# A change to a kernel

A Trainium2 kernel in raw Bass. Each change is traced through the code before it is run; then its result is given, and at the end why.

## The inputs

From the reference program:

~~~python
D_MODEL = 1024
BATCH = 1
SEQ = 512
DEPTH = 2
CTX_LEN = 256
GRID_W = 64
N_MOD = 6
RMS_EPS = 1e-6
NEG_INF = -1e30
D_POOL = D_MODEL // 2
POOL_WINDOWS = (2, 4, 8, 16)
D_POOL_GROUP = D_POOL // len(POOL_WINDOWS)
NA_HEAD_DIM = 64
D_NA = D_MODEL - D_POOL
NA_HEADS = D_NA // NA_HEAD_DIM
WIN_R = 8
WIN_C = 16
D_IN_EVEN = D_POOL + 3 * D_NA
RW_HEAD = 64
RW_HEADS = D_MODEL // RW_HEAD
DECAY_LORA = 64
AAA_LORA = 64
GATE_LORA = 128
GN_EPS = 64e-5
D_FF = 4 * D_MODEL
MEM_LEN = 256
HEAD_DIM = 64
N_CONV_GROUPS = 6
CONV_CH = N_CONV_GROUPS * HEAD_DIM
CONV_WIDTH = 31
N_Q_HEADS = 6
N_KV_HEADS = 2
SWA_Q = N_Q_HEADS * HEAD_DIM
SWA_KV = N_KV_HEADS * HEAD_DIM
WINDOW = 128
BLOCK = 128
N_MEM_HEADS = 4
MEM_W = N_MEM_HEADS * HEAD_DIM
D_MIX = CONV_CH + SWA_Q + MEM_W
D_IN = 2 * CONV_CH + SWA_Q + 2 * SWA_KV + MEM_W
D_FF_2 = 2816
ROPE_THETA = 10000.0
EPS = 1e-6
_drawn_inputs = setup_inputs
def setup_inputs(seed=0):
    out = dict(first_inputs(seed))
    for name, value in second_inputs(seed + 1).items():
        if name != "x":
            out[name + "_2"] = value
    return out
def setup_inputs(seed=0):
    import zlib
    import numpy as np
    out = dict(_drawn_inputs(seed))
    spreads = {}
    factors = {'ev_rpb': 8.0,
     'rw_w1': 8.0,
     'rw_w2': 8.0,
     'rw_a0': 3.79,
     'rw_a1': 4.809,
     'rw_a2': 4.802,
     'rw_kk': 3.08,
     'rw_lnb': 8.0,
     'ffn1_norm_2': 4.893,
     'mix_norm_2': 4.823,
     'conv_b_2': 2.883,
     'conv_ln_g_2': 4.988,
     'conv_ln_b_2': 5.543,
     'swa_q_norm_2': 8.0,
     'swa_k_norm_2': 8.0,
     'swa_sinks_2': 50.472,
     'mem_norm_2': 8.0,
     'mem_q_norm_2': 8.0,
     'mem_k_norm_2': 8.0,
     'ffn2_norm_2': 5.398}
    for name, (base, spread) in spreads.items():
        noise = np.random.default_rng([zlib.crc32(name.encode()), seed]).standard_normal(out[name].shape)
        drawn = base * np.exp(spread * noise) if base else spread * noise
        out[name] = jnp.asarray(drawn.astype(out[name].dtype))
    for name, factor in factors.items():
        out[name] = (out[name] * factor).astype(out[name].dtype)
    return out
~~~

## The kernel

This version passes the check below. Parts that the changes do not touch are left out, as marked.

~~~python
from collections import defaultdict
from contextlib import ExitStack
import numpy as np
import concourse.bass as bass
from concourse import mybir
P = 128
D = 1024
KD = D // P
LAT = 512
CTX = 256
TOK = LAT + CTX
FF1 = 4096
# ... lines 13 to 20 left out
UNIT = KD * TOK
PANEL = KD * COLS
POOL_WINDOWS = (2, 4, 8, 16)
TAPS = 31
# ... lines 25 to 41 left out
def pack_panels(a):
# ... lines 43 to 48 left out
    def add_cols(w, lo=0, hi=None):
        for c in range(lo, w.shape[1] if hi is None else hi, COLS):
            add(w[:, c:c + COLS])
    def add_mlp(w1, w2, beside=None):
        for step, (kind, g) in enumerate(mlp_steps(len(FF1_GROUPS))):
            if beside is not None and step in MOD_STEPS:
# ... lines 55 to 100 left out
def vector_parts():
# ... lines 102 to 113 left out
    for l in range(2):
        for name in ("ffn1_norm", "mix_norm", "mem_norm", "ffn2_norm", "final_norm"):
            yield f"{name}{l}", KD
        for name in ("conv_b", "conv_ln_g", "conv_ln_b"):
            yield f"{name}{l}", 3
        yield f"conv_w{l}", 3 * TAPS
# ... lines 120 to 126 left out
def pack_vectors(a):
# ... lines 128 to 143 left out
    for l in range(2):
        for name in ("ffn1_norm", "mix_norm", "mem_norm", "ffn2_norm", "final_norm", "conv_b", "conv_ln_g", "conv_ln_b"):
            put(f"{name}{l}", a[f"{name}_2"][l])
        put(f"conv_w{l}", a["conv_w_2"][l].reshape(TAPS, 3, P).transpose(1, 0, 2))
# ... lines 148 to 200 left out
def build_program(nc, panels, vecs, consts, x_in, c_in, mem_in, pool_w, bias, pos, window_in, out, x_save):
    npanels = panels.shape[0]
    with ExitStack() as ctx:
# ... lines 204 to 206 left out
        def sem(name):
            if name not in sems:
                sems[name] = ctx.enter_context(nc.semaphore(name))
            return sems[name]
# ... lines 211 to 220 left out
        stat = sb("stat", [P, 16])
        reset = sb("reset", [P, TOK])
        ps = ctx.enter_context(nc.psum_tensor("ps", [P, 8, 512], F32))
        def area(at, *shape):
            n = int(np.prod(shape))
            flat = arena[:, at:at + n]
            if len(shape) == 1:
                return flat
            names = " ".join("abcd"[:len(shape)])
            return flat.rearrange(f"p ({names}) -> p {names}", **{"abcd"[i]: s for i, s in enumerate(shape)})
        X0, H0, Y0, W0 = 0, UNIT, 2 * UNIT, 3 * UNIT
        RING0 = 5 * UNIT
        X, H, Y = (area(o, KD, TOK) for o in (X0, H0, Y0))
        ring = [area(RING0 + s * PANEL, KD, COLS) for s in range(RING)]
        hidden1 = [area(W0 + s * UNIT, KD, TOK) for s in range(2)]
        hidden2 = [area(W0 + s * KD * LAT, KD, LAT) for s in range(2)]
        Z = area(W0, KD, TOK)
        qT = area(W0, 4, TOK)
        kT = area(W0 + 4 * TOK, 4, TOK)
        vN = area(W0 + 8 * TOK, TOK // P, 512)
        pool_buf = [area(W0 + 12 * TOK + i * 792, 792) for i in range(3)]
        pool_wb = area(W0 + 12 * TOK + 3 * 792, 4, P)
        probs = area(H0, 3, TOK)
        probsT = area(H0 + 3 * TOK, 2, TOK)
        bias_sb = area(H0 + 5 * TOK, 2, 1024)
        B0 = W0
        q2 = area(B0, 6, LAT)
        mk2 = area(B0 + 6 * LAT, 2, CTX)
        v2 = area(B0 + 7 * LAT, 4, P)
        mv2 = area(B0 + 8 * LAT, 2, 256)
        conv_in = area(B0 + 9 * LAT, 3, TAPS - 1 + LAT)
        conv_y = area(B0 + 9 * LAT + 3 * (TAPS - 1 + LAT), 3, LAT)
        rope = area(W0 + 2 * KD * LAT, 2, LAT)
        rope_tmp = area(W0 + 2 * KD * LAT + 2 * LAT, 2, LAT)
        pos_i = area(W0 + 2 * KD * LAT + 4 * LAT, LAT)
        window = area(W0 + 2 * KD * LAT + 5 * LAT, 2 * P)
        sig = square[:, :, 0:LAT]
        def vcol(name, c=0, n=1):
            return vec[:, VEC_AT[name] + c:VEC_AT[name] + c + n]
        def ccol(name, c=0, n=1):
            return const[:, CONST_AT[name] + c:CONST_AT[name] + c + n]
        ident = ccol("ident", 0, P)
        head_ones = ccol("head_ones", 0, P)
        rotate = ccol("rotate", 0, P)
        SEG2 = ((0, 384), (384, TOK))
        SEG1 = ((0, LAT),)
        SEGM = ((LAT, TOK),)
        def norm_banks(lo, hi):
            return [(a, b, bank) for a, b, bank in ((lo, min(hi, LAT), 4), (max(lo, LAT), hi, 5)) if b > a]
        def norm_psum(lo, hi):
            flat = ps[:, 4:6, :].rearrange("p a b -> p (a b)")
            return flat[:, lo:hi]
        def even_units():
            units = []
            for h in range(8):
                base, ch = C * (h % 2), h // 2
                for qt in range(TOK // P):
                    lat = qt < LAT // P
                    lo = 0 if lat else LAT
                    units.append(dict(
                        q=qT[base:base + C, ch, qt * P:(qt + 1) * P],
                        keys=[kT[base:base + C, ch, a:b] for a, b in ([(0, LAT)] if lat else []) + [(LAT, TOK)]],
                        bias=bias_sb[:, h % 2, (7 - 2 * qt) * 64:(7 - 2 * qt) * 64 + LAT] if lat else None,
                        bias_head=h, width=TOK - lo, sink=None,
                        values=[vN[:, t, h * C:(h + 1) * C] for t in range(lo // P, TOK // P)],
                        base=base, dest=Y[base:base + C, 4 + ch, qt * P:(qt + 1) * P]))
            return units
        def conformer_units(l):
            units = []
            for i in range(6):
                base, ch = C * (i % 2), i // 2
                for qb in range(LAT // P):
                    lo = max(0, qb - 1)
                    n = (qb + 1 - lo) * P
                    units.append(dict(
                        q=q2[base:base + C, ch, qb * P:(qb + 1) * P],
                        keys=[q2[base:base + C, 3, lo * P:(qb + 1) * P]],
                        bias=window[:, 2 * P - n:2 * P], bias_head=None, width=n,
                        sink=vcol(f"sinks{l}", Q_ORDER[i]),
                        values=[v2[:, t, (i % 2) * C:(i % 2 + 1) * C] for t in range(lo, qb + 1)],
                        base=base, dest=Y[base:base + C, 3 + ch, qb * P:(qb + 1) * P]))
            for h in range(4):
                base, ch = C * (h % 2), h // 2
                for qb in range(LAT // P):
                    units.append(dict(
                        q=q2[base:base + C, 4 + ch, qb * P:(qb + 1) * P],
                        keys=[mk2[base:base + C, ch, :]], bias=None, bias_head=None, width=CTX, sink=None,
# ... lines 308 to 313 stand in the diff
        def turned_ps(width):
            return ps[:, 4:6, :].rearrange("p a b -> p (a b)")[:, 0:width]
        XX, MIX = Y, area(W0, KD, TOK)
        K = area(W0 + UNIT, KD, TOK)
        V = area(X0, CHUNKS, PAIRS, C)
        R = area(H0, KD, LAT)
        decay_in, a_in = area(H0 + KD * LAT, TOK), area(H0 + KD * LAT + TOK, TOK)
        gate_in = area(H0 + KD * LAT + 2 * TOK, LAT)
        LORA_SLOT = 3
        lora2 = area(RING0 + LORA_SLOT * PANEL, 3, D)
        k_sum = area(RING0 + LORA_SLOT * PANEL + 3 * D, LAT)
        y_pair = area(RING0 + LORA_SLOT * PANEL + 3 * D + LAT, LAT)
        state = sb("state", [P, 2, C])
        omka = sb("omka", [P, KD])
        w0_neg = sb("w0_neg", [P, 2, C])
        state_dec = sb("state_dec", [P, 2, C])
        chunk_decay = sb("chunk_decay", [P, 2, CHUNKS])
        WORK = ((Y0, 2 * UNIT), (RING0, 3 * PANEL))
        BLOCK = CHUNKS * C
        SET = 8 * BLOCK + 2 * LAT
        sets = []
        for o, _ in WORK:
            sets.append(dict(
                kr=area(o, CHUNKS, 2, C), bkn=area(o + 2 * BLOCK, CHUNKS, 2 * C),
                uv=area(o + 4 * BLOCK, CHUNKS, 2, C),
                bv=area(o + 6 * BLOCK, CHUNKS, C), xt=area(o + 7 * BLOCK, CHUNKS, C),
                gram=area(o + 8 * BLOCK, LAT // C, 2, C)))
        bk = area(Y0 + SET, CHUNKS, 2, C)
        couple = area(RING0 + SET, 2, CHUNKS, C)
        spare = [area(o + SET + 2 * BLOCK + k * TOK, TOK) for o, _ in WORK for k in range(4)]
        f_kk, f_a, f_inc, f_inv, f_kd = spare[0:5]
        chunked = lambda f: f.rearrange("p (c t) -> p c t", t=C)
        f_x, f_am, f_y1 = (chunked(f) for f in spare[5:8])
# ... lines 347 to 372 left out
                k = 0
                for slot, b in SLOTS:
                    if t < JOBS and b == 0:
                        e["features"](t, slot)
                    if 0 <= t - 1 < JOBS:
                        e["prepare"](t - 1, slot, b)
                    if 0 <= t - 2 and slot > 2 and k < 3 * CHUNKS:
                        e[("state_in", "solve", "state_out")[k % 3]](t - 2, k // 3)
                        k += 1
                assert t < 2 or k == 3 * CHUNKS
                if t >= 3 and t % 2 == 1:
                    e["readout"]((t - 3) // 2)
        def model(e):
            e["load"]()
            e["norm_mod"](0, 0)
            e["mod"](0, 0, 4)
            e["gains"](0, 0)
            e["even_in"]()
            e["gains"](0, 1)
            e["attention"](even_units(), None)
            e["project"](2, SEG2, Y, Z, "attn")
            e["post"](Z, 0, 1)
            e["norm_mod"](0, 2)
            e["mlp"](SEG2, True)
            e["post"](Y, 0, 3)
            e["gains"](1, 0)
            e["gains"](1, 1)
            e["norm_mod"](1, 0)
            e["odd_in"]()
            job_steps(e)
            e["odd_out"]()
            e["project"](2, SEG1, R, Z, "odd")
            e["post"](Z, 1, 1)
# ... lines 406 to 414 stand in the diff
                e["norm_vec"](0, LAT, "mix_norm", l, X)
                e["mix_in"](l)
                e["attention"](conformer_units(l), l)
                e["conv"](l)
                e["project"](2, SEG1, Y, None, "attn")
                e["norm_vec"](0, LAT, "ffn2_norm", l, X)
                e["swiglu"]()
                e["half_step"]()
                e["norm_vec"](0, LAT, "final_norm", l, X)
            e["store"]()
        block = ctx.enter_context(nc.Block())
        def counting():
            n = defaultdict(int)
            def more(name, k=1):
                n[name] += k
                return n[name]
            def one(name):
                n[name] += 1
                return 1
            return n, more, one
        @block.sync
        def _(sp):
            n, more, one = counting()
            ends = []
            def load_panel(tiles, width=PANEL):
                p = len(ends)
                if p >= RING:
                    if ends[p - RING] > 0:
                        sp.wait_ge(sem("tile_done"), ends[p - RING])
                sp.dma_start(arena[:, RING0 + (p % RING) * PANEL:RING0 + (p % RING) * PANEL + width],
                             panels[p, :, 0:width]).then_inc(sem(f"panel{p % RING}"), 16)
                n["tile"] += tiles
                ends.append(n["tile"])
# ... lines 448 to 460 left out
            def even_in():
                for j, tiles in enumerate((8, 8, 8, TOK // P)):
# ... lines 463 to 465 left out
            def project(count, segs, src, dest, ready):
                for _ in range(count):
                    load_panel(4 * len(segs))
            def mlp(segs, beside):
                for step, _ in enumerate(mlp_steps(len(FF1_GROUPS))):
# ... lines 471 to 478 left out
                            load_panel(4)
                    else:
                        for _ in range(2):
                            load_panel(4, FF2_GROUPS[g] * COLS)
            def odd_in():
                load_panel(5)
                for _ in range(2):
                    load_panel(8)
                for _ in range(2):
                    load_panel(CHUNKS)
                load_panel(0, 3 * D)
                for _ in range(2):
                    load_panel(4)
            def odd_out():
                if PAIRS > 0:
                    sp.wait_ge(sem("r_out"), PAIRS)
            def mix_in(l):
                for tiles in (4, 4, 4, 4, LAT // P):
                    load_panel(tiles)
            def store():
                if 10 * KD > 0:
                    sp.wait_ge(sem("x_chunk"), 10 * KD)
                sp.dma_start(out, X[:, :, 0:LAT]).then_inc(sem("stored"), 16)
                sp.wait_ge(sem("stored"), 16)
            skip = lambda *a: None
            model(dict(load=load, mod=mod, gains=skip, norm_mod=skip, even_in=even_in, attention=skip, project=project,
                       post=skip, mlp=mlp, odd_in=odd_in, features=skip, prepare=skip, state_in=skip, solve=skip, state_out=skip,
                       readout=skip, odd_out=odd_out, tables=skip, norm_vec=skip, swiglu=swiglu, half_step=skip,
                       mix_in=mix_in, conv=skip, store=store))
            assert len(ends) == npanels
        @block.gpsimd
        def _(pool):
            n, more, one = counting()
# ... lines 512 to 518 stand in the diff
                    if h is not None and h not in heads:
                        heads.append(h)
                        if len(heads) == 1:
                            if n["tile"] > 0:
                                pool.wait_ge(sem("tile_free"), n["tile"])
                        if len(heads) > 2:
                            if u - TOK // P > 0:
                                pool.wait_ge(sem("scored"), u - TOK // P)
                        pool.dma_start(bias_sb[:, h % 2, :], bias[h]).then_inc(sem(f"bias{h % 2}"), 16)
            def even_in():
                n["tile"] += 24 + TOK // P + 8 + 2 * 8
            def mod(i, lo, hi):
                n["tile"] += 2 * (hi - lo)
            def odd_in():
                if 2 * KD > 0:
                    pool.wait_ge(sem("x_chunk"), 2 * KD)
                pool.dma_start(x_save, X[:, :, 0:LAT]).then_inc(sem("x_saved"), 16)
            def half(h):
                return slice(C * h, C * h + C)
            def mask_couplings(j, level, dest, chunks):
                upper = "level_t" if j % 2 == 0 else "level"
                for h in range(2):
                    d = dest[half(h), chunks]
                    m = ccol(upper, C * level, C)[half(h), :].unsqueeze(1).broadcast_to(list(d.shape))
                    ins = pool.tensor_tensor(d, couple[half(h), h, chunks, :], m, ALU.mult)
                ins.then_inc(sem("masked"), one("masked"))
            def prepare(j, i, b):
                p, d = divmod(j, 2)
                if i == 0:
                    uv = sets[d]["uv"]
                    pool.wait_ge(sem("decayed"), more("decayed"))
                    for h, lo in ((0, C), (1, 0)):
                        ins = pool.tensor_copy(uv[lo:lo + C, :, h, :], V[lo:lo + C, :, p, :])
                    ins.then_inc(sem("values"), one("values"))
# ... lines 553 to 570 left out
            def tables():
# ... lines 572 to 576 left out
            model(dict(load=load, mod=mod, gains=skip, norm_mod=skip, even_in=even_in, attention=attention, project=skip,
                       post=skip, mlp=skip, odd_in=odd_in, features=skip, prepare=prepare, state_in=skip, solve=skip, state_out=skip,
                       readout=skip, odd_out=odd_out, tables=tables, norm_vec=skip, swiglu=skip, half_step=skip,
                       mix_in=skip, conv=skip, store=skip))
        @block.tensor
        def _(pe):
# ... lines 583 to 599 left out
            def columns(w, ms, src, segs, nk=KD, ready=None):
                for m in ms:
                    for a, b in segs:
                        accumulate(tile()[:, 0:b - a], lambda k: w[:, k, m * P:(m + 1) * P],
                                   lambda k: src[:, k, a:b], nk, ready)
                        ready = None
            def rows(w, lo, width, src, tok, cols, ready=None):
                for t in tok:
                    accumulate(tile()[:, 0:width], lambda k: src[:, k, t * P:(t + 1) * P],
                               lambda k: w[:, k, cols:cols + width], KD, ready)
                    ready = None
            def sums(lhs, count, lo, hi, src="square"):
# ... lines 612 to 614 left out
                for c in range(count):
                    if src == "square":
                        pe.wait_ge(sem("square"), more("square"))
                    for a, b, bank in norm_banks(lo, hi):
                        right = square[:, n["sq"] % 2, a - lo:b - lo] if src == "square" else conv_y[:, c, :]
                        ins = pe.matmul(ps[:, bank, 0:b - a], lhs, right, start=(c == 0), stop=(c == count - 1))
                    n["sq"] += src == "square"
# ... lines 622 to 642 left out
            def norm_vec(lo, hi, name, l, src):
                sums(ones[:, :], KD, lo, hi)
                n["source"] = "h_dve"
            def post(src, i, which):
# ... lines 647 to 662 left out
            def attention(units, l):
# ... lines 664 to 667 left out
                if n["unit"] > 0:
                    pe.wait_ge(sem("roped"), more("roped"))
# ... lines 670 to 702 left out
            def project(count, segs, src, dest, ready):
                if ready == "attn":
                    if n["unit"] > 0:
                        pe.wait_ge(sem("attended"), n["unit"])
                    if dest is None:
                        pe.wait_ge(sem("convolved"), more("convolved"))
                for _ in range(count):
                    columns(panel(), range(4), src, segs)
            def mlp(segs, beside):
                ready = "h_act"
                ends = {}
                for step, (kind, g) in enumerate(mlp_steps(len(FF1_GROUPS))):
# ... lines 715 to 784 left out
            def prepare(j, i, b):
                p, d = divmod(j, 2)
                S = sets[d]
                if 1 <= i <= GRAMS:
# ... lines 789 to 800 left out
                    for n_c, c in enumerate(pair):
# ... lines 802 to 807 left out
                    for n_c, c in enumerate(pair):
# ... lines 809 to 811 left out
                    for n_c, c in enumerate(pair):
# ... lines 813 to 942 left out
            model(dict(load=load, mod=mod, gains=skip, norm_mod=norm_mod, even_in=even_in, attention=attention,
                       project=project, post=post, mlp=mlp, odd_in=odd_in, features=features, prepare=prepare, state_in=state_in,
                       solve=solve, state_out=state_out, readout=readout, odd_out=skip, tables=skip,
                       norm_vec=norm_vec, swiglu=swiglu, half_step=skip, mix_in=mix_in, conv=conv, store=skip))
        @block.scalar
        def _(act):
# ... lines 949 to 954 left out
            def squares(src, count, lo, hi, ready):
                if sigmoid_used[-1] > 0:
                    act.wait_ge(sem("tile_free"), sigmoid_used[-1])
                for c in range(count):
# ... lines 959 to 961 left out
                    act.activation(square[:, n["sq"] % 2, 0:hi - lo], src(c), ACT.Square).then_inc(sem("square"), one("square"))
# ... lines 963 to 969 left out
                    return lambda c: None
                if kind == "x_chunk":
                    base = n["x_chunk"] - KD
                    return lambda c: act.wait_ge(sem("x_chunk"), base + c + 1)
                base = n["tile"] - KD
                return lambda c: act.wait_ge(sem("tile_free"), base + c + 1)
            def mod(i, lo, hi):
                n["tile"] += 2 * (hi - lo)
            def norm_mod(i, which):
                hi = TOK if (i, which) != (1, 2) else LAT
                squares(lambda c: X[:, c, 0:hi], KD, 0, hi, source())
                act.wait_ge(sem("gains"), more("gains")) if which == 0 and i == 0 else None
                if (i, which) != (0, 0):
                    if 1 + 1 if i == 0 else 4 > 0:
                        act.wait_ge(sem("gains"), 1 + 1 if i == 0 else 4)
                for c in range(KD):
                    act.wait_ge(sem("scaled"), more("scaled"))
                    for v, (a, b) in enumerate(((0, LAT), (LAT, TOK))):
                        if b <= hi:
                            ins = act.activation(H[:, c, a:b], H[:, c, a:b], ACT.Identity,
                                                 bias=mod_col(i, 3 * (which // 2), v, c), scale=gain[:, i, which, v, c:c + 1])
                    ins.then_inc(sem("h_act"), one("h_act"))
            def mod_col(i, part, v, c):
                return mod_sb[:, i, v, part * KD + c:part * KD + c + 1]
            def norm_vec(lo, hi, name, l, src):
                if lo == LAT:
                    act.wait_ge(sem("mem_in"), 16)
                    ready = lambda c: None
                else:
                    ready = source()
                squares(lambda c: X[:, c, lo:hi], KD, lo, hi, ready)
                if name == "final_norm":
                    n["x_chunk"] += KD
                    n["source"] = "x_chunk"
            def even_in():
                n["tile"] += 24 + TOK // P + 8 + 2 * 8
            def attention(units, l):
                base = n["unit"]
                for i in range(len(units) + 2):
                    if i < len(units):
                        unit, u = units[i], base + i
                        w = unit["width"]
                        act.wait_ge(sem("row_max"), more("row_max"))
                        act.activation(probs[:, u % 3, 0:w], probs[:, u % 3, 0:w], ACT.Exp,
                                           bias=stat[:, 4 * (u % 3) + 1:4 * (u % 3) + 2],
                                           accum_out=stat[:, 4 * (u % 3) + 2:4 * (u % 3) + 3]).then_inc(sem("exped"), one("exped"))
                        if unit["sink"] is not None:
                            act.activation(stat[:, 4 * (u % 3) + 3:4 * (u % 3) + 4], unit["sink"], ACT.Exp,
                                               bias=stat[:, 4 * (u % 3) + 1:4 * (u % 3) + 2]).then_inc(sem("exped_sink"), one("exped_sink"))
                    if i >= 2:
                        unit, u = units[i - 2], base + i - 2
                        w = unit["width"]
                        act.wait_ge(sem("turned"), more("turned"))
                        if u - 1 > 0:
                            act.wait_ge(sem("output"), u - 1)
                        act.copy(probsT[:, u % 2, 0:w], turned_ps(w)).then_inc(sem("turned_copy"), one("turned_copy"))
                n["unit"] += len(units)
            def project(count, segs, src, dest, ready):
                n["tile"] += 4 * count * len(segs)
                n["source"] = "tile"
                n["last"] = len(segs)
            def post(src, i, which):
                hi = TOK if i == 0 else LAT
                nseg = n["last"]
                base = n["tile"] - KD * nseg
                squares(lambda c: src[:, c, 0:hi], KD, 0, hi, lambda c: act.wait_ge(sem("tile_free"), base + nseg * (c + 1)))
                n["x_chunk"] += KD
                n["source"] = "x_chunk"
            def mlp(segs, beside):
                for step, (kind, g) in enumerate(mlp_steps(len(FF1_GROUPS))):
                    if beside and step in MOD_STEPS:
                        mod(1, 2 * (step - MOD_STEPS[0]), 2 * (step - MOD_STEPS[0]) + 2)
                    for c in range(8):
                        for a, b in segs:
                            if kind == "up":
# ... lines 1045 to 1080 left out
            def features(j, i):
                p, d = divmod(j, 2)
                for at_slot, what in FEATURE_SLOTS:
# ... lines 1084 to 1094 left out
                    if what == "decay":
                        act.wait_ge(sem("exponents"), 2 * j) if j > 0 else None
                        dest, bias = f_cs, vcol(f"w0{d}", p)
                    else:
                        act.wait_ge(sem("keys"), j) if j > 0 else None
                        dest, bias = f_a, vcol(f"a0{d}", p)
                    for bank, (a, b) in zip((4, 5), SEG2):
                        act.wait_ge(sem("feature_pe"), more("feature_pe"))
                        act.activation(dest[:, a:b], ps[:, bank, 0:b - a], ACT.Sigmoid, bias=bias).then_inc(
# ... lines 1104 to 1107 left out
                if i == EXPONENT_SLOT:
# ... lines 1109 to 1111 left out
                    act.activation(f_inc, f_cs, ACT.Exp, scale=-E_HALF).then_inc(sem("exponents"), one("exponents"))
                    act.activation(f_inv, f_cs, ACT.Exp, scale=E_HALF).then_inc(sem("exponents"), one("exponents"))
# ... lines 1114 to 1153 left out
            def tables():
                act.wait_ge(sem("angle"), more("angle"))
                act.activation(rope[:, 1, :], rope_tmp[:, 0, :], ACT.Sin).then_inc(sem("sine"), one("sine"))
                act.activation(rope[:, 0, :], rope_tmp[:, 0, :], ACT.Sin, scale=0.5).then_inc(sem("sine"), one("sine"))
            def mix_in(l):
                mem, heads = n["tile"], n["tile"] + 4
                gates = heads + 6
                for u in range(MIX_TILES):
                    if u in (1, 3, 5):
                        act.wait_ge(sem("tile_done"), gates + u + 1)
                        act.activation(conv_y[:, u // 2, :], ps[:, (gates + u) % 4, :], ACT.Sigmoid).then_inc(
                            sem("sigmoid"), one("sigmoid"))
                    if u < 8:
                        src = q2[:, u, :] if u < 6 else mk2[:, u - 6, :]
                        copied = heads + u + 1 if u < 6 else mem + u - 6 + 1
                        squares(lambda c: src, 1, 0, LAT if u < 6 else CTX, lambda c: act.wait_ge(sem("tile_free"), copied))
                n["tile"] += 4 + 12 + LAT // P
            def conv(l):
# ... lines 1172 to 1174 left out
                squares(lambda c: conv_y[:, c, :], 3, 0, LAT, lambda c: act.wait_ge(sem("centred"), more("centred")))
                for c in range(3):
                    act.wait_ge(sem("conv_z"), more("conv_z"))
                    act.activation(sig[:, c % 2, :] if c < 2 else rstd[:, 0:LAT], conv_y[:, c, :], ACT.Sigmoid).then_inc(sem("conv_sigmoid"), one("conv_sigmoid"))
            skip = lambda *a: None
            model(dict(load=load, mod=mod, gains=skip, norm_mod=norm_mod, even_in=even_in, attention=attention,
                       project=project, post=post, mlp=mlp, odd_in=odd_in, features=features, prepare=prepare, state_in=skip, solve=solve,
                       state_out=skip, readout=readout, odd_out=skip, tables=tables, norm_vec=norm_vec, swiglu=swiglu,
                       half_step=half_step, mix_in=mix_in, conv=conv, store=skip))
        @block.vector
        def _(dve):
# ... lines 1186 to 1193 left out
            def load():
                dve.wait_ge(sem("small_in"), 32)
                settle(dve.tensor_scalar(omka[:, :], vcol("ka", 0, KD), -1.0, 1.0, ALU.mult, ALU.add))
                dve.wait_ge(sem("sigmoid_c"), more("sigmoid_c"))
                dve.tensor_tensor(silu_c[:, :, :], silu_c[:, :, :], raw_c[:, :, :], ALU.mult).then_inc(sem("silu"), one("silu"))
            def mod(i, lo, hi):
                for j in range(lo, hi):
# ... lines 1201 to 1205 left out
                    b = vcol(f"ada_b{i}", 4 * j, 4)
# ... lines 1207 to 1209 left out
            def gains(i, part):
                if n["tile"] > 0:
                    dve.wait_ge(sem("tile_free"), n["tile"])
                for which in ((0,), (1, 2, 3))[part]:
                    for v in range(2):
                        g = vcol(f"norm_g{i}{which}", 0, KD)
# ... lines 1216 to 1234 left out
            def norm_vec(lo, hi, name, l, src):
                r = inverse_root(KD, lo, hi, 1.0 / D, 1e-6)
                dest, signal = (X, "x_chunk") if name == "final_norm" else (H, "h_dve")
                for c in range(KD):
                    dve.scalar_tensor_tensor(dest[:, c, lo:hi], X[:, c, lo:hi], vcol(f"{name}{l}", c), r, ALU.mult,
# ... lines 1240 to 1245 left out
            def even_in():
# ... lines 1247 to 1249 left out
                dve.wait_ge(sem("const_in"), 16)
                settle(dve.memset(u, 0.0))
                for g, w in enumerate(POOL_WINDOWS):
                    for a, b, o in parts:
                        dve.tensor_copy(u[:, o:o + b - a], tile()[:, 0:b - a]).then_inc(sem("tile_free"), one("tile_free"))
                    dve.wait_ge(sem("tile_free"), n["tile_free"])
                    src, width = u, 1
                    while width < w:
                        dest = s0 if src is not s0 else s1
                        m = 792 - 2 * width + 1
                        settle(dve.tensor_tensor(dest[:, 0:m], src[:, 0:m], src[:, width:width + m], ALU.add))
                        src, width = dest, 2 * width
                    edge = ccol("pool_edge", 2 * (w // 2 - 1), w)
                    diff = Y[:, 4 + g, :]
                    for a, b, o in parts:
                        ins = dve.tensor_scalar(diff[:, a:b], src[:, o - w // 2:o - w // 2 + b - a], 1.0 / w, None, ALU.mult)
                    settle(ins)
                    for a, b, o in parts:
                        dve.tensor_tensor(diff[:, a:a + w // 2], diff[:, a:a + w // 2], edge[:, 0:w // 2], ALU.mult)
                        ins = dve.tensor_tensor(diff[:, b - w // 2:b], diff[:, b - w // 2:b], edge[:, w // 2:w], ALU.mult)
                    settle(ins)
                    for a, b, o in parts:
                        ins = dve.tensor_tensor(diff[:, a:b], diff[:, a:b], u[:, o:o + b - a], ALU.subtract)
                    ins.then_inc(sem("pooled"), one("pooled"))
                    dve.wait_ge(sem("pooled"), n["pooled"])
                mod(0, 4, 6)
                copies(qT, range(4), SEG2)
                mod(0, 6, 8)
                copies(kT, range(4), SEG2)
                mod(0, 8, 10)
                for t in range(TOK // P):
                    dve.tensor_copy(vN[:, t, :], tile()).then_inc(sem("tile_free"), one("tile_free"))
                mod(0, 10, 12)
                for g in range(4):
# ... lines 1284 to 1295 stand in the diff
                base = n["unit"]
                scale = C ** -0.5
                for i in range(len(units) + 4):
                    if i < len(units):
                        unit, u = units[i], base + i
                        w, o = unit["width"], 4 * (u % 3)
                        dve.wait_ge(sem("scores"), more("scores"))
                        if u - 2 > 0:
                            dve.wait_ge(sem("turned"), u - 2)
                        S, raw = probs[:, u % 3, :], scores_ps(u, w)
                        wb = 0
                        if unit["bias"] is not None:
                            wb = min(w, LAT)
                            if unit["bias_head"] is not None:
                                h = unit["bias_head"]
                                dve.wait_ge(sem(f"bias{h % 2}"), 16 * (h // 2 + 1))
                            ins = dve.scalar_tensor_tensor(S[:, 0:wb], raw[:, 0:wb], scale, unit["bias"], ALU.mult, ALU.add)
                        if wb < w:
                            ins = dve.tensor_scalar(S[:, wb:w], raw[:, wb:w], scale, None, ALU.mult)
                        ins.then_inc(sem("scored"), one("scored"))
                        dve.wait_ge(sem("scored"), n["scored"])
                        settle(dve.tensor_reduce(stat[:, o:o + 1], S[:, 0:w], AX.X, ALU.max))
                        if unit["sink"] is not None:
                            settle(dve.tensor_tensor(stat[:, o:o + 1], stat[:, o:o + 1], unit["sink"], ALU.max))
                        dve.tensor_scalar(stat[:, o + 1:o + 2], stat[:, o:o + 1], -1.0, None, ALU.mult).then_inc(sem("row_max"), one("row_max"))
                    if 1 <= i <= len(units):
                        unit, u = units[i - 1], base + i - 1
                        w, o = unit["width"], 4 * (u % 3)
                        dve.wait_ge(sem("exped"), more("exped"))
                        if unit["sink"] is not None:
                            dve.wait_ge(sem("exped_sink"), more("exped_sink"))
                            settle(dve.tensor_tensor(stat[:, o + 2:o + 3], stat[:, o + 2:o + 3], stat[:, o + 3:o + 4], ALU.add))
                        settle(dve.reciprocal(stat[:, o + 2:o + 3], stat[:, o + 2:o + 3]))
                        dve.tensor_scalar(probs[:, u % 3, 0:w], probs[:, u % 3, 0:w], stat[:, o + 2:o + 3], None,
                                              ALU.mult).then_inc(sem("probs"), one("probs"))
                    if l is not None and i < TAPS:
                        conv_tap(l, i)
# ... lines 1333 to 1338 left out
            def project(count, segs, src, dest, ready):
                for c in range(4 * count):
                    for a, b in segs:
                        bank = tile()[:, 0:b - a]
                        if dest is None:
# ... lines 1344 to 1347 left out
            def post(src, i, which):
# ... lines 1349 to 1353 left out
                for c in range(KD):
                    for v, (a, b) in enumerate(streams):
                        ins = dve.scalar_tensor_tensor(src[:, c, a:b], src[:, c, a:b], gain[:, i, which, v, c:c + 1],
                                                       r[:, a:b], ALU.mult, ALU.mult)
                    ins.then_inc(sem("gated"), one("gated"))
                for c in range(KD):
                    dve.wait_ge(sem("gated"), n["gated"] - KD + c + 1)
                    dve.tensor_tensor(X[:, c, 0:hi], X[:, c, 0:hi], src[:, c, 0:hi], ALU.add).then_inc(sem("x_chunk"), one("x_chunk"))
# ... lines 1362 to 1367 left out
            def mlp(segs, beside):
                for step, (kind, g) in enumerate(mlp_steps(len(FF1_GROUPS))):
# ... lines 1370 to 1399 left out
            def odd_in():
# ... lines 1401 to 1408 left out
                def mix(mu, dest, hi):
                    for c in range(KD):
                        dve.scalar_tensor_tensor(dest[:, c, 0:hi], XX[:, c, 0:hi], vcol(f"mu{mu}", c), H[:, c, 0:hi],
# ... lines 1412 to 1439 left out
            def features(j, i):
                p, d = divmod(j, 2)
                inv, b, kd = chunked(f_inv), chunked(f_a), chunked(f_kd)
                for at_slot, what in FEATURE_SLOTS:
                    if at_slot != i:
                        continue
                    if what == "norm" and d == 0:
                        dve.tensor_scalar(f_kk, K[:, p, :], vcol("kk", p), None, ALU.mult).then_inc(
# ... lines 1448 to 1453 left out
                    elif what == "rate":
                        dve.wait_ge(sem("feature_read"), more("feature_read", 2))
                        settle(dve.tensor_scalar(f_kd, f_a, vcol("ka", p), omka[:, p:p + 1], ALU.mult, ALU.add))
# ... lines 1457 to 1481 left out
            def prepare(j, i, b):
# ... lines 1483 to 1487 left out
                if i == 0:
# ... lines 1489 to 1497 left out
                    if d == 1:
                        settle(dve.scalar_tensor_tensor(R[:, p, :], k_sum, vcol("rk", p), R[:, p, :], ALU.mult, ALU.mult))
# ... lines 1500 to 1567 left out
            def readout(p):
# ... lines 1569 to 1578 left out
                settle(dve.scalar_tensor_tensor(y_pair, y_pair, vcol("lng", p), rstd[:, 0:LAT], ALU.mult, ALU.mult))
                settle(dve.scalar_tensor_tensor(y_pair, y_pair, vcol("lnb", p), v_turned, ALU.add, ALU.add))
                dve.tensor_tensor(R[:, p, :], y_pair, ps[:, 3, :], ALU.mult).then_inc(sem("r_out"), one("r_out"))
            def tables():
# ... lines 1583 to 1600 left out
            def mix_in(l):
                settle(dve.memset(conv_in[:, :, 0:TAPS - 1], 0.0))
                for c in range(2):
                    dve.tensor_copy(mk2[:, c, :], tile()[:, 0:CTX]).then_inc(sem("tile_free"), one("tile_free"))
                for t in range(2):
                    dve.tensor_copy(mv2[:, t, :], tile()[:, 0:CTX]).then_inc(sem("tile_free"), one("tile_free"))
                for c in range(6):
                    dve.tensor_copy(q2[:, c, :], tile()).then_inc(sem("tile_free"), one("tile_free"))
                gains = ["swa_q_norm"] * 3 + ["swa_k_norm"] + ["mem_q_norm"] * 2 + ["mem_k_norm"] * 2
                for u in range(MIX_TILES):
                    a = conv_in[:, min(u // 2, 2), TAPS - 1:]
                    if u >= 6:
                        dve.tensor_copy(v2[:, u - 6, :], tile()[:, 0:P]).then_inc(sem("tile_free"), one("tile_free"))
                    elif u % 2 == 0:
                        dve.tensor_copy(a, tile()).then_inc(sem("tile_free"), one("tile_free"))
                    else:
                        gate = tile()
                        dve.wait_ge(sem("sigmoid"), more("sigmoid"))
                        dve.wait_ge(sem("tile_free"), n["tile_free"])
                        dve.tensor_tensor(a, a, conv_y[:, u // 2, :], ALU.mult).then_inc(sem("tile_free"), one("tile_free"))
                    if u < 8:
                        hi = LAT if u < 6 else CTX
                        t = q2[:, u, :] if u < 6 else mk2[:, u - 6, :]
                        r = inverse_root(1, 0, hi, 1.0 / C, 1e-6)
                        ins = dve.scalar_tensor_tensor(t, t, vcol(f"{gains[u]}{l}"), r, ALU.mult, ALU.mult)
                        if u < 4:
                            ins.then_inc(sem("normed"), one("normed"))
                            dve.wait_ge(sem("normed"), n["normed"])
                        else:
                            settle(ins)
                    if 1 <= u <= 4:
                        t = q2[:, u - 1, :]
                        dve.wait_ge(sem("rotated"), more("rotated"))
                        dve.tensor_tensor(rope_tmp[:, 0, :], ps[:, 5, :], rope[:, 1, :], ALU.mult).then_inc(
                            sem("rotated_read"), one("rotated_read"))
                        settle(dve.tensor_tensor(t, t, rope[:, 0, :], ALU.mult))
                        settle(dve.tensor_tensor(t, t, rope_tmp[:, 0, :], ALU.add))
# ... lines 1638 to 1643 stand in the diff
                    dve.scalar_tensor_tensor(conv_y[:, c, :], ps[:, 4, :], -1.0 / 384, conv_y[:, c, :], ALU.mult, ALU.add).then_inc(sem("centred"), one("centred"))
                dve.wait_ge(sem("centred"), n["centred"])
                dve.tensor_copy(stat[:, 14:15], conv_y[:, 0, 0:1]).then_inc(sem("var"), one("var"))
                r = inverse_root(3, 0, LAT, 1.0 / 384, 1e-6)
                for c in range(3):
                    settle(dve.scalar_tensor_tensor(conv_y[:, c, :], conv_y[:, c, :], vcol(f"conv_ln_g{l}", c), r, ALU.mult,
                                                    ALU.mult))
                for c in range(3):
                    dve.tensor_scalar(conv_y[:, c, :], conv_y[:, c, :], vcol(f"conv_ln_b{l}", c), None, ALU.add).then_inc(sem("conv_z"), one("conv_z"))
                for c in range(3):
                    dve.wait_ge(sem("conv_sigmoid"), more("conv_sigmoid"))
                    s = sig[:, c, :] if c < 2 else rstd[:, 0:LAT]
                    ins = dve.tensor_tensor(Y[:, c, 0:LAT], conv_y[:, c, :], s, ALU.mult)
                ins.then_inc(sem("convolved"), one("convolved"))
            skip = lambda *a: None
            model(dict(load=load, mod=mod, gains=gains, norm_mod=norm_mod, even_in=even_in, attention=attention,
                       project=project, post=post, mlp=mlp, odd_in=odd_in, features=features, prepare=prepare, state_in=state_in, solve=skip,
                       state_out=state_out, readout=readout, odd_out=skip, tables=tables, norm_vec=norm_vec,
                       swiglu=swiglu, half_step=half_step, mix_in=mix_in, conv=conv, store=skip))
def kernel(**inputs):
    import numpy as _np
    import concourse.bacc as _bacc
    from concourse import mybir as _mybir
    from concourse.bass_utils import run_bass_kernel_spmd as _run
    a = {k: _np.asarray(v) for k, v in inputs.items()}
    def features(x):
        return x.reshape(-1, KD, P).transpose(2, 1, 0)
    arrays = dict(
        panels=pack_panels(a), vecs=pack_vectors(a), consts=pack_constants(),
        x_in=features(_np.concatenate([a["x"][0], a["ctx"][0]], 0)),
        c_in=features(_np.stack([a["c"][0], a["c_ctx"]], 0)),
        mem_in=features(a["mem_2"][0]),
        pool_w=a["ev_pool_w"][0].transpose(1, 0, 2),
        bias=pack_bias(a["ev_rpb"][0]),
# ... lines 1678 to 1688 left out
~~~

## The check

Each version is built for the chip and then run in the instruction-level simulator with its race detector on. The run must end, and the outputs must be finite and agree with the reference within bounds. A version can fail by a data race, a semaphore race, a deadlock, NaN or inf, wrong values, a read of memory that it has not written, or a refusal by the build. The simulator fills memory that was never written with NaN and refuses most reads of bytes that still belong to an earlier tile.

## Change 1, to the kernel above

~~~diff
--- before.py
+++ after.py
@@ -308,6 +308,7 @@
                         values=[mv2[:, t, h * C:(h + 1) * C] for t in range(2)],
                         base=base, dest=Y[base:base + C, 6 + ch, qb * P:(qb + 1) * P]))
             return units
+        DVE_CHANNELS, POOL_CHANNELS = (0,), (1, 2)
         MIX_TILES = 6 + LAT // P
         def scores_ps(u, width):
             return ps[:, 2 * (u % 2):2 * (u % 2) + 2, :].rearrange("p a b -> p (a b)")[:, 0:width]
@@ -406,9 +407,10 @@
             e["norm_mod"](1, 2)
             e["mlp"](SEG1, False)
             e["post"](Y, 1, 3)
-            e["tables"]()
             for l in range(2):
                 e["norm_vec"](0, LAT, "ffn1_norm", l, X)
+                if l == 0:
+                    e["tables"]()
                 e["swiglu"]()
                 e["half_step"]()
                 e["norm_vec"](LAT, TOK, "mem_norm", l, X)
@@ -512,7 +514,20 @@
             def load():
                 pool.dma_start(pool_wb, pool_w).then_inc(sem("pool_w"), 16)
                 pool.memset(ones[:, :], 1.0).then_inc(sem("ones"), one("ones"))
+            def conv_taps(l):
+                pool.wait_ge(sem("roped"), more("roped"))
+                for tap in range(TAPS):
+                    for c in POOL_CHANNELS:
+                        w, src = vcol(f"conv_w{l}", c * TAPS + tap), conv_in[:, c, tap:tap + LAT]
+                        if tap == 0:
+                            ins = pool.tensor_scalar(conv_y[:, c, :], src, w, vcol(f"conv_b{l}", c), ALU.mult, ALU.add)
+                        else:
+                            pool.wait_ge(sem("pool_tap"), n["pool_tap"] - len(POOL_CHANNELS) + 1)
+                            ins = pool.scalar_tensor_tensor(conv_y[:, c, :], src, w, conv_y[:, c, :], ALU.mult, ALU.add)
+                        ins.then_inc(sem("pool_tap"), one("pool_tap"))
             def attention(units, l):
+                if l is not None:
+                    conv_taps(l)
                 heads = []
                 for u, unit in enumerate(units):
                     h = unit["bias_head"]
@@ -1284,12 +1299,12 @@
                     for a, b in SEG2:
                         dve.tensor_scalar(Y[:, g, a:b], tile()[:, 0:b - a], vcol("pool_scale", g), None, ALU.mult).then_inc(sem("tile_free"), one("tile_free"))
             def conv_tap(l, tap):
-                for c in range(3):
+                for c in DVE_CHANNELS:
                     w, src = vcol(f"conv_w{l}", c * TAPS + tap), conv_in[:, c, tap:tap + LAT]
                     if tap == 0:
                         ins = dve.tensor_scalar(conv_y[:, c, :], src, w, vcol(f"conv_b{l}", c), ALU.mult, ALU.add)
                     else:
-                        dve.wait_ge(sem("tap"), n["tap"] - 2)
+                        dve.wait_ge(sem("tap"), n["tap"] - len(DVE_CHANNELS) + 1)
                         ins = dve.scalar_tensor_tensor(conv_y[:, c, :], src, w, conv_y[:, c, :], ALU.mult, ALU.add)
                     ins.then_inc(sem("tap"), one("tap"))
             def attention(units, l):
@@ -1638,6 +1653,7 @@
                 dve.tensor_copy(stat[:, 15:16], q2[:, 0, 0:1]).then_inc(sem("roped"), one("roped"))
             def conv(l):
                 dve.wait_ge(sem("tap"), n["tap"])
+                dve.wait_ge(sem("pool_tap"), more("pool_tap", TAPS * len(POOL_CHANNELS)))
                 dve.tensor_copy(stat[:, 15:16], conv_y[:, 0, 0:1]).then_inc(sem("tapped"), one("tapped"))
                 dve.wait_ge(sem("summed"), more("summed", 3))
                 for c in range(3):
~~~

### Trace

1. The hunks in order.
 - New `DVE_CHANNELS, POOL_CHANNELS = (0,), (1, 2)`; Python constants only.
 - `e["tables"]()` moves from before the `l` loop to after the first `norm_vec(... "ffn1_norm", 0, X)`; touches rope, rope_tmp, pos_i, window, semaphores `angle` and `sine`.
 - New Pool `conv_taps(l)`: waits `roped`, reads `conv_in` and `vec`, writes `conv_y[:, 1:3]`, increments `pool_tap`.
 - Pool `attention` calls it when `l is not None`.
 - DVE `conv_tap` runs channel 0 alone, and its wait becomes `n["tap"] - len(DVE_CHANNELS) + 1`.
 - DVE `conv` also waits `pool_tap` at 62 more before signalling `tapped`.

2. Does the moved `tables` alter an order that something relied on? Every engine runs the same `model`, so the move applies to all five. PE and SP map `tables` to skip. Pool maps `norm_vec` to skip, so its instruction sequence around `tables` is unchanged.
 ACT now runs `squares` for norm 0, then `act.wait_ge(sem("angle"), ...)`, then two Sin activations. DVE runs norm 0 and then its table code.
 A cycle would need ACT's squares to depend on the tables. They wait through `source()` on X chunks from `post(Y,1,3)`, which is earlier. DVE's norm needs PE sums, and these need the `square` increments that ACT now issues first. After that `angle` and `sine` follow on the two engines. No cycle appears in the printed lines; the Pool and DVE table bodies are left out.

3. Do the table bytes meet another tile at the later point? The tables start at W0+2*8*512 = W0+8192 and end at W0+8192+5*512+256 = W0+11008. `hidden2` occupies W0 to W0+8192. conv_y ends at W0+9*512+3*542+3*512 = W0+7770. The norm between old and new place writes H and uses square and rstd, none in that range.
 Hidden1 reaches W0+12288, but its last readers precede `post(Y,1,3)`, still before the tables. A later position only adds predecessors on DVE and ACT. First use of rope is in `mix_in`, after swiglu, and first use of window is in attention. This question closes.

4. Does `roped` cover what Pool reads? DVE's `mix_in` ends with `dve.tensor_copy(stat[:, 15:16], ...).then_inc(sem("roped"), ...)`, one per layer. Pool's own counter gives 1 for l=0 and 2 for l=1, and even attention passes `None`, so it adds no trip.
 `conv_in` pads: `settle(dve.memset(conv_in[:, :, 0:TAPS - 1], 0.0))`. Body channel 1: copy at u=2, product at u=3; channel 2: copy at u=4, product at u=5. After u=5 DVE still runs inverse roots, settled gains and tile copies before `roped`. The Trainium skill describes VectorE's queue as strict FIFO and its DRAIN as holding the next start until the pipe empties, though it warns that this is no visibility fence for a same-engine read. Here the u=5 product is followed on DVE by settles, each a wait on a later instruction, so `roped` comes well after it. `tap + LAT` runs from 512 to 542, exactly the channel row.

5. Who last used conv_y before Pool's tap 0? ACT wrote gates into `conv_y[:, u // 2, :]`, and DVE read them after `sem("sigmoid")`, at u=1,3,5, before `roped`. Pool overwrites only after `roped`. The tap-0 form takes weight and bias and does not read conv_y, so no unwritten or stale read occurs. `vec` arrived under `small_in`, which DVE awaited in `load`; Pool receives that order through `roped`.

6. Pool count by hand. Layer 0, tap 0: c=1 makes n=1, c=2 makes n=2. Tap 1, c=1: waits 2-2+1 = 1, the tap-0 c=1 result. Tap 1, c=2: n=3, waits 2, the tap-0 c=2 result. Tap 15, c=1: n=30, waits 29, and increment 29 is tap 14, c=1. Tap 30, c=2: n=61, waits 60, its tap-29 result; the end is 62. Layer 1, tap 1, c=1: n=64, waits 63.
 Could c=2's increment satisfy the wait meant for c=1? The Trainium skill (GPSIMD reference) says each core starts N+1 only after its share of N, and an instruction completes when all eight cores are done. So instruction N cannot complete after N+1. The same page's warning about cross-core stale reads does not bite: the operation is elementwise within a partition, and a completion wait is present anyway.

7. DVE count. With one channel the wait is `n["tap"]`: tap 1 waits 1, tap 30 waits 30; layer 1, tap 1 waits 32. Each is the previous tap on the same bytes. Six times four plus four times four units give 40, so `range(44)` covers 31 taps. The old three-channel constant 2 equals 3-1, consistent.

8. Are later readers ordered after Pool? `conv` waits its own `tap`, then `pool_tap` at 62 (l=0) and 124 (l=1), then issues the copy that increments `tapped`. DVE's centring reads channels 1 and 2 after the wait. ACT squares follow `centred`. PE's reads of `conv_y[:, c, :]` sit behind a left-out wait; `tapped` exists for that and now follows both engines. `sem("pool_tap")` has Pool as its only incrementer, and nothing clears it in printed lines.

9. Reuse in layer 1: DVE's memset and copies into conv_in come after its wait on 62, so Pool's layer-0 reads are finished. ACT's new gates into conv_y go behind layer-1 PE tiles, after layer-0 `convolved`. Pool tap 0 of layer 1 again waits `roped`.

10. Could Pool stall the others? Its bias loop has `h is None` for all conformer units, so nothing on PE or ACT waits on Pool there except DVE's `conv`. Pool needs only `roped`, which precedes attention. No cycle.

11. Legality: all Pool operands are SBUF fp32, no PSUM; `[P, 1]` scalars come from `vec`. Pool `tensor_tensor` and `tensor_copy` are already printed; `tensor_scalar` and `scalar_tensor_tensor` with pointer scalars on Pool are new in the printed lines. The Trainium skill does not say whether GpSimd takes that second form, so a build refusal remains an open residue, without a printed line that shows it.

12. Weighing: counts, orders and bytes all close. The riskiest new access is DVE and PE reading Pool's conv_y channels, closed by `dve.wait_ge(sem("pool_tap"), more("pool_tap", TAPS * len(POOL_CHANNELS)))` ahead of `tapped`. The forecast is a pass, with a refusal of the Pool operation as the main remaining possibility.

Verdict before the run: it passes the check (chance of passing: 77 in 100).

### Result

The version was refused by the build.

~~~text
ValueError: I-922: Engine Pool is invalid for TensorScalarPtr instruction. Must be DVE. A scalar_tensor_tensor runs only on the Vector engine (DVE), and the compiler refuses the program. Use nc.vector.scalar_tensor_tensor
  line 592, in _: model(dict(load=load, mod=mod, gains=skip, norm_mod=skip, even_in=even_in, attention=attention, project=skip,
  line 419, in model: e["attention"](conformer_units(l), l)
  line 530, in attention: conv_taps(l)
  line 526, in conv_taps: ins = pool.scalar_tensor_tensor(conv_y[:, c, :], src, w, conv_y[:, c, :], ALU.mult, ALU.add)
~~~

## Trying a fix

Step 11 left this refusal open: I-922 rejects Pool for `pool.scalar_tensor_tensor`, line 526, tap 1, channel 1. Tap 0's `pool.tensor_scalar` got past construction. The multiply-add must be split into `tensor_scalar` and `tensor_tensor`, with scratch for the product and a completion wait between them on Pool. Other printed calls use DVE.

~~~diff
--- before.py
+++ after.py
@@ -255,4 +255,5 @@
         pos_i = area(W0 + 2 * KD * LAT + 4 * LAT, LAT)
         window = area(W0 + 2 * KD * LAT + 5 * LAT, 2 * P)
+        tap_product = area(W0 + 2 * KD * LAT + 5 * LAT + 2 * P, LAT)
         sig = square[:, :, 0:LAT]
         def vcol(name, c=0, n=1):
@@ -523,6 +524,8 @@
                             ins = pool.tensor_scalar(conv_y[:, c, :], src, w, vcol(f"conv_b{l}", c), ALU.mult, ALU.add)
                         else:
-                            pool.wait_ge(sem("pool_tap"), n["pool_tap"] - len(POOL_CHANNELS) + 1)
-                            ins = pool.scalar_tensor_tensor(conv_y[:, c, :], src, w, conv_y[:, c, :], ALU.mult, ALU.add)
+                            pool.wait_ge(sem("pool_tap"), n["pool_tap"])
+                            pool.tensor_scalar(tap_product, src, w, None, ALU.mult).then_inc(sem("pool_product"), one("pool_product"))
+                            pool.wait_ge(sem("pool_product"), n["pool_product"])
+                            ins = pool.tensor_tensor(conv_y[:, c, :], conv_y[:, c, :], tap_product, ALU.add)
                         ins.then_inc(sem("pool_tap"), one("pool_tap"))
             def attention(units, l):
~~~

The refused operation is gone from Pool. The product occupies W0+11008 to W0+11520, after `window` and before the ring at W0+12288. The full `pool_tap` wait protects both the accumulator and the reused scratch; `pool_product` orders the add. `pool_tap` still gains 62 per layer, so `conv` needs no change. Remaining risks are a left-out user of those bytes, a later refusal of Pool's `tensor_scalar`, or an earlier ordering fault hidden by the build. A pass is likely. Chance of passing: 85 in 100.

The patched version passed the check.

The pass confirms the split and that Pool accepts both halves in this check; it was not run on a chip. The patch cures the fault and keeps channels 1 and 2 on Pool. With one scratch tile, each product must also wait for the other channel's last add, an order the refused version did not ask for. "must be split into `tensor_scalar` and `tensor_tensor`" goes too far: `tensor_tensor` with a broadcast weight, as in `mask_couplings`, could form the product, though that form was not run. Another user of the scratch in left-out lines was only named as a risk.

## Why change 1 failed

The rule that decides the case is the builder's, given in its message: the fused scalar and two-tensor operation belongs to the Vector engine. Operands, counts and waits play no part in the refusal. Before the change, `for c in range(3):` in DVE's `conv_tap` kept all three channels on the allowed engine.

On a chip. The build refuses this version, so no program exists and nothing reaches a chip.

The trace in hindsight. Step 11 met the fault and did not settle it: after "a build refusal remains an open residue", step 12 still forecast a pass, with that refusal as the main remaining possibility. Step 11's legality test went as far as SBUF operands and `[P, 1]` scalars; whether the engine has the instruction was left unsettled.

The printed code gave a warning, not the rule: every other printed `scalar_tensor_tensor` is issued by `dve`, while the Pool compute calls printed before the change are `tensor_tensor`, `tensor_copy` and `memset`. The builder's engine rule itself was needed to be certain. Step 11 listed `tensor_scalar` as new too, but left only the second form open. The patched version bears that out: it passes with `tensor_scalar` on Pool.

Step 6's conclusion that an instruction cannot complete after the next is an inference from per-core progress and the completion rule over all eight cores. Step 4's statement that each settle is "a wait on a later instruction" rests on the unprinted body of `settle`; that settles follow the u=5 product is printed. The counts of steps 6 and 8 recount correctly: 62 and 124 per layer end, a wait for 29 at tap 15 with c=1 and for 60 at tap 30 with c=2.

To carry over. When a change moves arithmetic from the Vector engine to Pool, check each instruction form against what that engine accepts, apart from its operands and waits. A `scalar_tensor_tensor` is refused on Pool, while the passing code issues `tensor_scalar` and `tensor_tensor` there.
